# A change to a kernel

A Trainium2 kernel in Tile. Each change is traced through the code before it is run; then its result is given, and at the end why.

## The inputs

From the reference program:

~~~python
D_MODEL = 1024
BATCH = 1
SEQ = 1024
DEPTH = 2
GDN_HEADS = 4
GDN_DK = 128
GDN_DV = 128
CONV_WIDTH = 4
GDN_CHUNK = 64
ATT_HEADS = 4
ATT_DH = 128
IDX_HEADS = 4
IDX_DH = 64
TOPK_MAX = 256
Q_BLOCK = 128
GLA_HEADS = 4
GLA_DK = D_MODEL // 2 // GLA_HEADS
GLA_DV = D_MODEL // GLA_HEADS
GLA_RANK = 16
GLA_TAU = 16.0
GLA_CHUNK = 64
N_GROUPS = 4
EXPERTS_PER_GROUP = 8
N_EXPERTS = N_GROUPS * EXPERTS_PER_GROUP
TOP_K_EXPERTS = 2
D_EXPERT = 512
MOE_BLOCK = 128
ROPE_THETA = 10000.0
EPS = 1e-6
GDN_QK = GDN_HEADS * GDN_DK
GDN_V = GDN_HEADS * GDN_DV
ATT_W = ATT_HEADS * ATT_DH
EVEN_SPLITS = [GDN_QK, GDN_QK, GDN_V, GDN_V, GDN_HEADS, GDN_HEADS,
               ATT_W, ATT_W, ATT_W, IDX_HEADS * IDX_DH, IDX_DH, IDX_HEADS]
EVEN_IN = int(sum(EVEN_SPLITS))
EVEN_MIX = GDN_V + ATT_W
ODD_SPLITS = [GLA_HEADS * GLA_DK, GLA_HEADS * GLA_DK, GLA_HEADS * GLA_DV,
              GLA_HEADS * GLA_DV, GLA_RANK]
ODD_IN = int(sum(ODD_SPLITS))
ODD_MIX = GLA_HEADS * GLA_DV
~~~

The reference program's inputs, by name, type and shape:

~~~text
x: float32 [1, 1024, 1024]
c: float32 [1, 1024]
positions: int32 [1, 1024]
ada_w: float32 [2, 1024, 6144]
ada_b: float32 [2, 6144]
norm_mix: float32 [2, 1024]
norm_ffn: float32 [2, 1024]
even_w_in: float32 [1, 1024, 3916]
gdn_conv_w: float32 [1, 4, 1536]
gdn_a_log: float32 [1, 4]
gdn_dt_bias: float32 [1, 4]
gdn_out_norm: float32 [1, 128]
even_w_out: float32 [1, 1024, 1024]
gla_w_in: float32 [1, 1024, 3088]
gla_w_gate2: float32 [1, 16, 512]
gla_b_gate2: float32 [1, 512]
gla_out_norm: float32 [1, 256]
gla_w_out: float32 [1, 1024, 1024]
router_group_w: float32 [2, 1024, 4]
router_group_b: float32 [2, 4]
router_exp_w: float32 [2, 4, 1024, 8]
router_exp_b: float32 [2, 4, 8]
exp_w1: float32 [2, 32, 1024, 512]
exp_w3: float32 [2, 32, 1024, 512]
exp_w2: float32 [2, 32, 512, 1024]
final_norm: float32 [1024]
~~~

## The kernel

This version passes the check below. Parts that the changes do not touch are left out, as marked.

~~~python
import math
from contextlib import ExitStack
import numpy as np
import concourse.bass as bass
import concourse.tile as tile
from concourse import mybir
F32 = mybir.dt.float32
F32R = mybir.dt.float32r
BF = mybir.dt.bfloat16
I32 = mybir.dt.int32
I16 = mybir.dt.int16
U8 = mybir.dt.uint8
AF = mybir.ActivationFunctionType
OP = mybir.AluOpType
AX = mybir.AxisListType
PSUM = bass.MemoryType.PSUM
DRAM = bass.MemoryType.DRAM
P = 128
T = 1024
NT = T // P
D = 1024
KD = D // P
NE = 32
NX = 15
EPS = 1e-6
NEG = -1e30
F4 = [P, 4, P]
def bcast(ap, n):
    return bass.AP(tensor=ap.tensor, offset=ap.offset, ap=[[0, n]] + [list(x) for x in ap.ap])
def merge(gens):
    gens = list(gens)
    while gens:
        gens = [g for g in gens if next(g, g) is not g]
        yield
def chain(gens):
    for g in gens:
        yield from g
def take_turns(gens):
    gens = list(gens)
    while gens:
        g = gens.pop(0)
        if next(g, g) is not g:
            gens.append(g)
            yield
def run(gen):
    for _ in gen:
        pass
def as4(p):
    return p.rearrange("p (h t) -> p h t", h=4)
def col4(x):
    return x[:, :, None].to_broadcast(F4)
class Trunk:
    def __init__(self, tc, ctx, d, out):
        self.tc, self.nc, self.ctx, self.d, self.out = tc, tc.nc, ctx, d, out
        self.cp = ctx.enter_context(tc.tile_pool(name="const", bufs=1))
        self.dram = ctx.enter_context(tc.tile_pool(name="scratch", bufs=1, space=DRAM))
        v = tc.nc.vector
        self.tt, self.ts, self.stt, self.red = v.tensor_tensor, v.tensor_scalar, v.scalar_tensor_tensor, v.tensor_reduce
        self.act, self.mm, self.tr = tc.nc.scalar.activation, tc.nc.tensor.matmul, tc.nc.tensor.transpose
    def pool(self, st, name, bufs=1, **kw):
        return st.enter_context(self.tc.tile_pool(name=name, bufs=bufs, reuse_waits="tile", **kw))
    def psum(self, st, name):
        return self.pool(st, name, space=PSUM)
    def state(self):
        self.x1 = self.dram.tile([T, D], F32, name="x1")
        self.hbuf = self.dram.tile([T, D], F32, name="hbuf")
        self.ybuf = self.dram.tile([2 * T, D], F32, name="ybuf")
        self.x2 = self.dram.tile([T, D], F32, name="x2")
        self.obuf = self.dram.tile([T, D], F32, name="obuf")
    def mm3(self, ps, a, b, first, last):
        (ah, al), (bh, bl) = a, b
        self.mm(ps, ah, bh, start=first, stop=False)
        self.mm(ps, ah, bl, start=False, stop=False)
        self.mm(ps, al, bh, start=False, stop=last)
    def rsqrt(self, pool, out, ss, scale, eps, name):
        n = ss.shape[-1]
        y = pool.tile([P, n], F32, name=name + "y", bufs=2)
        t = pool.tile([P, n], F32, name=name + "t", bufs=2)
# ... lines 79 to 81 left out
        for _ in range(3):
            if n == 1:
                self.stt(t, out, y, out, op0=OP.mult, op1=OP.mult)
            else:
                self.tt(t, out, out, op=OP.mult)
                self.tt(t, t, y, op=OP.mult)
            self.ts(t, t, -0.5, 1.5, op0=OP.mult, op1=OP.add)
            self.tt(out, out, t, op=OP.mult)
    def four(self, p, lhs, rhs):
        for h in range(4):
            self.mm(p[:, h * P:(h + 1) * P], lhs[:, h], rhs[:, h], start=True, stop=True)
    def flip4(self, p, x):
        for h in range(4):
            self.tr(p[:, h * P:(h + 1) * P], x[:, h], self.ident)
    def constants(self):
        nc, cp, ts, tt = self.nc, self.cp, self.ts, self.tt
        with self.tc.tile_pool(name="cinit", bufs=1) as p:
            jp = p.tile([P, P], I32, name="jp")
            nc.gpsimd.iota(jp, pattern=[[1, P]], base=0, channel_multiplier=-1)
            row = p.tile([P, P], I32, name="row")
            col = p.tile([P, P], I32, name="col")
            nc.gpsimd.iota(row, pattern=[[0, P]], base=0, channel_multiplier=1)
            nc.gpsimd.iota(col, pattern=[[1, P]], base=0, channel_multiplier=0)
            self.ident, self.tri, self.low, self.upp = (cp.tile([P, P], F32, name=n) for n in ("ident", "tri", "low", "upp"))
            for t, op in ((self.ident, OP.is_equal), (self.tri, OP.is_ge), (self.low, OP.is_lt), (self.upp, OP.is_gt)):
                ts(t, jp, 0.0, None, op0=op)
            self.ones = cp.tile([P, P], F32, name="ones")
            nc.vector.memset(self.ones, 1.0)
            xr = p.tile([P, P], I32, name="xr")
            tt(xr, row, col, op=OP.bitwise_xor)
            xf = p.tile([P, P], F32, name="xf")
            nc.vector.tensor_copy(xf, xr)
            self.mU = cp.tile([P, 7, P], U8, name="mU")
            t = p.tile([P, P], F32, name="t")
# ... lines 116 to 122 left out
            ii = p.tile([P, 1], I32, name="ii")
            ts(ii, row[:, :1], 7, None, op0=OP.bitwise_and)
            iif = p.tile([P, 1], F32, name="iif")
            nc.vector.tensor_copy(iif, ii)
            ci = p.tile([P, 8], F32, name="ci")
# ... lines 128 to 130 left out
            self.io128 = cp.tile([P, P], BF, name="io128")
            nc.vector.tensor_copy(self.io128, col)
            self.io8, self.io8m, self.pcol = (cp.tile([P, n], F32, name=x) for n, x in ((8, "io8"), (8, "io8m"), (1, "pcol")))
# ... lines 134 to 136 left out
    def rope_tables(self, cp):
        nc, ts, stt = self.nc, self.ts, self.stt
        inv = (np.float32(1.0) / np.power(np.float32(10000.0), np.arange(0, 128, 2, dtype=np.float32) / np.float32(128))).astype(np.float32)
        self.cos = cp.tile([P, NT, 64], F32, name="cos")
        self.sin = cp.tile([P, NT, 64], F32, name="sin")
        with self.tc.tile_pool(name="rinit", bufs=1) as p:
            pos = p.tile([P, NT], I32, name="pos")
            nc.scalar.dma_start(pos, self.d["positions"].rearrange("b (i p) -> p (b i)", p=P))
            posf = p.tile([P, NT], F32, name="posf")
            nc.vector.tensor_copy(posf, pos)
            iv = p.tile([P, 64], F32, name="iv")
            for j in range(64):
                nc.gpsimd.memset(iv[:, j:j + 1], float(inv[j]))
            ang = p.tile([P, NT, 64], F32, name="ang")
# ... lines 151 to 155 left out
            for dst, sh, add in ((self.sin, 0.0, 0.0), (self.cos, 0.25, math.pi / 2)):
                n = p.tile([P, NT * 64], F32, name="n")
                r = p.tile([P, NT * 64], F32, name="r")
# ... lines 159 to 163 left out
                stt(r, n, -c3, r, op0=OP.mult, op1=OP.add)
                ts(r, r, add, 3.1415925, op0=OP.add, op1=OP.min)
                ts(r, r, -3.1415925, None, op0=OP.max)
                self.act(dst.rearrange("p a b -> p (a b)"), r, AF.Sin)
    def cond_setup(self):
        nc, cp = self.nc, self.cp
        c = cp.tile([P, KD], F32, name="ccol")
        nc.scalar.dma_start(c, self.d["c"].rearrange("b (k p) -> p (b k)", p=P))
        s = cp.tile([P, KD], F32, name="csil")
        self.act(s, c, AF.Silu)
        nc.vector.tensor_copy(self.cond, s[:, :, None].to_broadcast([P, KD, 32]))
        self.COL = {}
        self.mods = self.dram.tile([2, 6 * D], F32, name="mods")
    def ada_steps(self, rounds, wp, pp, load, wait):
        nc, cp = self.nc, self.cp
        n, total = 0, 2 * KD * len(rounds)
        w = load(0)
        for layer, g in rounds:
            bias = wp.tile([P, 512], F32, name="adab", bufs=1)
# ... lines 183 to 185 left out
            ps = pp.tile([P, 512], F32, name="ada", bufs=1)
            for k in range(KD):
                for u in range(2):
                    n += 1
                    ahead = load(n) if n < total else None
                    for j in range(2):
                        q = 32 * (2 * u + j)
# ... lines 193 to 198 left out
            self.tt(mr, ps, bias, op=OP.add)
            for _ in range(wait):
                yield
            if g:
# ... lines 203 to 206 left out
            pt = pp.tile([P, 512], F32, name="ada", bufs=1)
            for c in range(4):
                self.tr(pt[:, c * P:(c + 1) * P], mr[:, c * P:(c + 1) * P], self.ident)
            col = cp.tile([P, 4, 4], F32, name=f"col{layer}{g}")
            nc.vector.tensor_copy(col, pt.rearrange("p (c j r) -> p j c r", c=4, j=4)[:, :, :, 0])
            self.COL[layer, g] = col
    def ada_tile(self, i, rounds):
        (layer, g), (k, u) = rounds[i // (2 * KD)], divmod(i % (2 * KD), 2)
        c0 = g * 2048 + u * 1024
        return self.d["ada_w"][layer, k * P:(k + 1) * P, c0:c0 + 1024]
    def mod_col(self, layer, v):
        g, j = divmod(2 * v, 4)
        return self.COL[layer, g][:, j:j + 2].rearrange("p j c -> p (j c)")
    def mod_row(self, layer, v):
        return bcast(self.mods[layer, v * D:(v + 1) * D], P)
    def normalise(self, sp, xs, junk):
        n = len(xs)
        ss = sp.tile([P, n], F32, name="nss", bufs=2)
        rs = sp.tile([P, n], F32, name="nrs", bufs=2)
        for j, x in enumerate(xs):
            self.act(junk, x, AF.Square, accum_out=ss[:, j:j + 1])
        self.rsqrt(sp, rs, ss, 1.0 / D, EPS, "nr")
        for j, x in enumerate(xs):
            self.ts(x, x, rs[:, j:j + 1], None, op0=OP.mult)
    def mixer_norm(self, layer, get, sp, pp, tag, hh, hl):
        nc, act = self.nc, self.act
        gcol = sp.tile([P, KD], F32, name="gcol")
        nc.scalar.dma_start(gcol, self.d["norm_mix"][layer].rearrange("(k p) -> p k", p=P))
        a = sp.tile([P, KD], F32, name="acol")
        sh, sc = self.mod_col(layer, 0), self.mod_col(layer, 1)
        self.stt(a, sc, 1.0, gcol, op0=OP.add, op1=OP.mult)
        for i0 in range(0, NT, 2):
            for n, y in enumerate(get(i0)):
                i = i0 + n
                hf = sp.tile([P, KD, P], F32, name="nhf", bufs=2)
                for u in range(2):
                    pt = pp.tile([P, 512], F32, name=tag, bufs=2)
# ... lines 244 to 246 left out
                    for c in range(4):
                        k = u * 4 + c
                        if c % 2:
                            act(hf[:, k], pt[:, c * P:(c + 1) * P], AF.Identity, scale=a[:, k:k + 1], bias=sh[:, k:k + 1])
                        else:
                            self.ts(hf[:, k], pt[:, c * P:(c + 1) * P], a[:, k:k + 1], sh[:, k:k + 1], op0=OP.mult, op1=OP.add)
                sl = slice(i * P, (i + 1) * P)
# ... lines 254 to 256 left out
    def load_group(self, wp, w, c0, cols, width):
        v = w.rearrange("(k p) n -> p k n", p=P)
        hi = wp.tile([P, KD, width], F32R, name="whi", bufs=2)
        lo = wp.tile([P, KD, width], F32R, name="wlo", bufs=2)
        for h in range(4):
            ks = slice(2 * h, 2 * h + 2)
            raw = wp.tile([P, 2, width], F32, name="wraw", bufs=3)
            self.nc.sync.dma_start(raw[:, :, :cols], v[:, ks, c0:c0 + cols])
            self.act(hi[:, ks, :cols], raw[:, :, :cols], AF.Copy)
            self.tt(lo[:, ks, :cols], raw[:, :, :cols], hi[:, ks, :cols].bitcast(F32), op=OP.subtract)
        return hi, lo
    def tok_proj(self, pp, hT, w, i, cols):
        (hh, hl), (hi, lo) = hT, w
        ps = pp.tile([P, 512], F32, name="pj", bufs=3)
        sl = slice(i * P, (i + 1) * P)
        for k in range(KD):
            self.mm3(ps[:, :cols], (hh[:, k, sl], hl[:, k, sl]), (hi[:, k, :cols], lo[:, k, :cols]), k == 0, k == KD - 1)
        return ps
    def chan_proj(self, pp, hT, w, c, u):
        (hh, hl), (hi, lo) = hT, w
        ps = pp.tile([P, 512], F32, name="pj", bufs=3)
        sl, cc = slice(u * 512, (u + 1) * 512), slice(c * P, (c + 1) * P)
        for k in range(KD):
            self.mm3(ps, (hi[:, k, cc], lo[:, k, cc]), (hh[:, k, sl], hl[:, k, sl]), k == 0, k == KD - 1)
        return ps
    def load_cols(self, r, pp, tag, rows, n, dst):
        self.nc.scalar.dma_start(r, rows)
        pt = pp.tile([P, 512], F32, name=tag, bufs=2)
        self.tr(pt[:, :n], r, self.ident[:n, :n])
        self.nc.vector.tensor_copy(dst, pt[:, :n])
    def even_keep(self, st):
        nc = self.nc
        kp = self.pool(st, "keep0")
        self.cond = kp.tile([P, KD, 32], F32, name="cond")
        self.blk = kp.tile([P, 16], F32, name="blk")
        self.in8 = kp.tile([P, 8], F32, name="in8")
        self.at8 = kp.tile([P, 8], U8, name="at8")
        self.same8 = kp.tile([P, P], F32, name="same8")
        self.ab = kp.tile([P, NT, 8], F32, name="ab")
        self.gdec = {n: kp.tile([P, NT, 4], F32, name="g" + n) for n in ("g", "beta", "nbeta")}
        self.gexp = kp.tile([P, 3, NT, 4], F32, name="gexp")
        self.nm = {}
        for i in range(NT):
            S = (i + 1) * P
            self.nm[i] = kp.tile([P, S], BF, name=f"nm{i}")
# ... lines 302 to 305 left out
    def even_inproj(self):
# ... lines 307 to 309 left out
        self.qkvT = self.dram.tile([12, P, T], F32, name="qkvT")
        self.zs = self.dram.tile([T, 512], F32, name="zs")
        self.vb = self.dram.tile([T, 512], F32, name="vb")
        self.qbT = self.dram.tile([4, P, T], F32, name="qbT")
        self.kbT = self.dram.tile([4, P, T], F32, name="kbT")
        W = 324
# ... lines 316 to 320 left out
        pp = self.psum(s3, "psA")
        hT = hh, hl = hp.tile([P, KD, T], F32R, name="hh"), hp.tile([P, KD, T], F32R, name="hl")
# ... lines 323 to 325 left out
        for i in range(NT):
            x = xp.tile([P, D], F32, name=f"x{i}")
            nc.sync.dma_start(x, d["x"][0, i * P:(i + 1) * P, :])
            xs.append(x)
        junk = xp.tile([P, D], BF, name="junk")
        wide = {}
        def first(i):
            k, u = divmod(i, 2)
            if u == 0:
                wide[k] = wp.tile([P, KD * W], F32, name="aw", tag="wlo" if k % 2 else "whi", bufs=2)[:, :2048]
                nc.sync.dma_start(wide[k], d["ada_w"][0, k * P:(k + 1) * P, :2048])
            return wide[k][:, u * 1024:(u + 1) * 1024]
# ... lines 338 to 345 left out
        def later(i):
            x = ap_.tile([P, 1024], F32, name="adaw", bufs=2)
            nc.gpsimd.dma_start(x, self.ada_tile(i, rounds))
            return x
        ada = self.ada_steps(rounds, ap_, pp, later, 2)
        ip = self.pool(s2, "idx")
        iq = hp.tile([P, 3, T], F32, name="iT")
        wi = hp.tile([P, NT, 4], F32, name="wi")
        def rope(mk, x, o, i, H, E, step):
            cs = self.cos[:, i, None, None, ::step].to_broadcast([P, H, 2, E])
            sn = self.sin[:, i, None, None, ::step].to_broadcast([P, H, 2, E])
            b = mk([P, H, 2, E], "rb")
            tt(o, x, cs, op=OP.mult)
            tt(b, x, sn, op=OP.mult)
            tt(o[:, :, 0], o[:, :, 0], b[:, :, 1], op=OP.subtract)
            tt(o[:, :, 1], o[:, :, 1], b[:, :, 0], op=OP.add)
        def im(shape, name):
            return ip.tile(shape, F32, name=name, tag="im", bufs=3)
        for i in range(NT):
# ... lines 365 to 371 left out
            pt = pp.tile([P, 512], F32, name="tp", bufs=2)
# ... lines 373 to 380 left out
        def m2(shape, name):
            return sp.tile(shape, F32, name=name, tag="m2", bufs=4)
        def m4(shape, name):
            return sp.tile(shape, F32, name=name, tag="m4", bufs=3)
        def score(i):
            S = (i + 1) * P
            sc = m4([P, S], "sc")
            n = 1 if S <= 512 else 2
            for u in range(n):
                c = slice(u * S // n, (u + 1) * S // n)
                for h in range(4):
                    b = 64 * (h % 2)
                    ps = pp.tile([P, 512], F32, name="sc", bufs=2)
# ... lines 394 to 404 left out
        cw = sp.tile([P, 48], F32, name="cw")
# ... lines 406 to 429 left out
        for _ in self.select_keys(ep, score):
            next(cv)
        sel = self.select(ep)
        for n, _ in enumerate(cv):
# ... lines 434 to 449 left out
        def turn(a, dst, i):
            pt = pp.tile([P, 512], F32, name="tp", bufs=2)
            af = a.rearrange("p h u e -> p (h u e)")
            for c in range(2):
                self.tr(pt[:, c * P:(c + 1) * P], af[:, c * P:(c + 1) * P], self.ident)
            o = m2([P, 2, P], "qo")
            act(o, pt[:, :256].rearrange("p (c t) -> p c t", c=2), AF.Copy)
            nc.scalar.dma_start(dst[:, :, i * P:(i + 1) * P].rearrange("c p t -> p c t"), o)
# ... lines 458 to 477 left out
        def values():
            for u in range(2):
                wg = self.load_group(wp, w, 3080 + u * 256, 256, W)
                for i in range(NT):
                    ps = self.tok_proj(pj, hT, wg, i, 256)
                    o = wp.tile([P, 256], F32, name="vo", tag="wraw", bufs=3)
                    act(o, ps[:, :256], AF.Copy)
                    nc.scalar.dma_start(self.vb[i * P:(i + 1) * P, u * 256:u * 256 + 256], o)
                    yield
        return values(), st
    def select_keys(self, sp, score):
        ts = self.ts
        self.shi, self.slo = {}, {}
        for i in range(2, NT):
            S = (i + 1) * P
            self.shi[i] = sp.tile([P, S], I16, name=f"hi{i}")
            self.slo[i] = sp.tile([P, S], I16, name=f"lo{i}")
            u = score(i).bitcast(I32)
            t1, key = (sp.tile([P, T], I32, name=n, tag="t4", bufs=2)[:, :S] for n in ("skt", "skk"))
# ... lines 497 to 503 left out
    def select(self, sp):
        nc, tt, ts, stt = self.nc, self.tt, self.ts, self.stt
        hi, lo = self.shi, self.slo
        def t4(S, name, dt=F32):
            return sp.tile([P, T], dt, name=name, tag="t4", bufs=2)[:, :S]
        def t2(S, name, dt=BF):
            return sp.tile([P, T], dt, name=name, tag="t2", bufs=2)[:, :S]
        def search(eng, ids):
            n = len(ids)
            tgt, cnt, cand, ge, ph, pl, need, up = (sp.tile([P, n], F32, name=x + eng)
                                                    for x in ("tgt", "cnt", "cand", "ge", "ph", "pl", "need", "up"))
            def count(src, j, c):
                S = src.shape[-1]
                jk = sp.tile([P, T], U8, name="jk" + eng)
                if eng == "v":
                    ts(jk[:, :S], src, c[:, j:j + 1], 0.0, op0=OP.is_ge, op1=OP.add, accum_out=cnt[:, j:j + 1])
                else:
                    self.act(jk[:, :S], src, AF.Sign, bias=c[:, j:j + 1], accum_out=cnt[:, j:j + 1])
            def above(dst, p, step):
                if eng == "v":
                    o = ts(dst, p, step, None, op0=OP.add)
                else:
                    o = ts(dst, p, -1.0, 0.5 - step, op0=OP.mult, op1=OP.add)
                self.tc.keep_in_program_order(o)
            def bits(src, p):
                nc.vector.memset(p, -32768.0)
                for b in range(15, -1, -1):
                    bit = float(1 << b)
                    above(cand, p, bit)
                    for j, i in enumerate(ids):
                        count(src[i], j, cand)
                    tt(ge, cnt, tgt, op=OP.is_ge)
                    stt(p, ge, bit, p, op0=OP.mult, op1=OP.add)
                    yield
# ... lines 538 to 545 left out
            else:
                for j, i in enumerate(ids):
                    S = (i + 1) * P
                    ts(tgt[:, j:j + 1], cnt[:, j:j + 1], -1.0, 512.0 - 2 * S, op0=OP.mult, op1=OP.add)
            for j, i in enumerate(ids):
                S = (i + 1) * P
# ... lines 552 to 557 left out
            for j, i in enumerate(ids):
                S = (i + 1) * P
# ... lines 560 to 572 left out
    def decay(self, sp, pp):
        nc, d, tt, ts, act = self.nc, self.d, self.tt, self.ts, self.act
        al, db = (sp.tile([P, 4], F32, name=n) for n in ("al", "db"))
# ... lines 576 to 579 left out
        y, e, u, r = (sp.tile(sm, F32, name="s" + n) for n in ("y", "e", "u", "r"))
# ... lines 581 to 601 left out
        ps = pp.tile([P, 512], F32, name="tp", bufs=2)
# ... lines 603 to 605 left out
    def even_mix(self, values, held):
# ... lines 607 to 609 left out
        with ExitStack() as st:
            dp = self.pool(st, "gdn")
            pg = self.psum(st, "psG")
            pre = {}
            def prep(i):
                def g_ps():
                    return pg.tile([P, 512], F32, name=f"g{i % 2}", bufs=2)
                def t4(name):
                    return dp.tile(F4, F32, name=name, bufs=2)
                qkv = dp.tile([P, 12, P], F32, name="qkv", bufs=2)
                nc.sync.dma_start(qkv, self.qkvT[:, :, i * P:(i + 1) * P].rearrange("c p t -> p c t"))
                ss = dp.tile([P, 8], F32, name="ss", bufs=2)
                rr = dp.tile([P, 8], F32, name="rr", bufs=2)
# ... lines 623 to 637 left out
                G = t4("Y")
# ... lines 639 to 646 left out
                DM = t4("DM")
# ... lines 648 to 650 left out
                DB = t4("DB")
                nc.gpsimd.tensor_tensor(DB, DM, col4(nbeta[:, i]), op=OP.mult)
                yield
                kqT = dp.tile([P, 4, 2, P], F32, name="kqT", bufs=2)
# ... lines 655 to 660 left out
                N, A = t4("N"), t4("A")
# ... lines 662 to 670 left out
                M = t4("Y")
                nc.gpsimd.tensor_tensor(M.rearrange("p h (b c) -> p h b c", c=8), N.rearrange("p h (b c) -> p h b c", c=8),
                                        self.blk[:, None, :, None].to_broadcast(b8), op=OP.mult)
                C = dp.tile([P, 4, 8], F32, name="C", bufs=2)
# ... lines 675 to 677 left out
                R = dp.tile([P, 4, 8, 8], F32, name="R8", bufs=2)
# ... lines 679 to 683 left out
                W8 = dp.tile([P, 4, 8, 8], F32, name="W8", bufs=2)
                act(W8, p[:, :256].rearrange("p (h c k) -> p h c k", h=4, c=8), AF.Copy)
                X = dp.tile([P, 4, 8], F32, name="X8", bufs=2)
                u = dp.tile([P, 4, 8], F32, name="u8", bufs=2)
# ... lines 688 to 696 left out
                for l in range(3, 7):
# ... lines 698 to 703 left out
                    Y = t4("Y")
# ... lines 705 to 710 left out
                pre[i] = v, kn, kqT, A, V
            run(merge([values, prep(0), prep(1)]))
            held.close()
            self.stream_pools(0)
            gp = self.pool(st, "att")
            kv = self.pool(st, "kv")
            pp = self.psum(st, "psB")
            kbT = kv.tile([P, 4, T], F32, name="kbT")
            vb = kv.tile([P, NT, 512], F32, name="vb")
            gn = kv.tile([P, P], F32, name="gn")
            nc.scalar.dma_start(gn, bcast(d["gdn_out_norm"][0], P))
            S = kv.tile(F4, F32, name="S")
            nc.gpsimd.memset(S, 0.0)
            def step(i, oc):
                def s_ps():
                    return pp.tile([P, 512], F32, name="st", bufs=1)
                def t4(name):
                    return gp.tile(F4, F32, name=name)
                v, kd, kqT, A, V = pre.pop(i)
                p1 = s_ps()
                self.four(p1, kqT[:, :, 0], S)
                r = t4("r")
                tt(r, as4(p1), col4(E[:, 0, i]), op=OP.mult)
                tt(r, v, r, op=OP.subtract)
                yield
                p2 = s_ps()
                self.four(p2, kqT[:, :, 1], S)
                o = t4("o")
                tt(o, as4(p2), col4(E[:, 0, i]), op=OP.mult)
                yield
                p3 = s_ps()
                self.four(p3, V, r)
                vn = t4("vn")
                tt(vn, as4(p3), col4(beta[:, i]), op=OP.mult)
                yield
                p5 = s_ps()
                self.four(p5, kd, vn)
                tt(S, S, col4(E[:, 2, i]), op=OP.mult)
                tt(S, S, as4(p5), op=OP.add)
                yield
                p4 = s_ps()
                self.four(p4, A, vn)
                tt(o, o, as4(p4), op=OP.add)
                z = t4("z")
                nc.sync.dma_start(z.rearrange("p h t -> p (h t)"), self.zs[i * P:(i + 1) * P, :])
                nc.gpsimd.tensor_tensor(z, z, gn[:, None, :].to_broadcast(F4), op=OP.mult)
                yield
                tt(r, o, o, op=OP.mult)
                ss = gp.tile([P, 4], F32, name="oss")
                rr = gp.tile([P, 4], F32, name="orr")
                self.red(ss, r, axis=AX.X, op=OP.add)
                self.rsqrt(gp, rr, ss, 1.0 / P, EPS, "go")
                tt(o, o, col4(rr), op=OP.mult)
                tt(as4(oc[:, :512]), o, z, op=OP.mult)
                yield
            def head(i, h, oc, qT, ta, tb):
                n = (i + 1) * P
                scale = P ** -0.5
                nch = 1 if n <= 512 else 2
                w = n // nch
                L = gp.tile([P, T], F32, name="L", bufs=2)
                mx = gp.tile([P, 4], F32, name="mx", bufs=2)
                for c in range(nch):
                    p = ta[0].tile([P, 512], F32, name=ta[1], bufs=ta[2])
                    mm(p[:, :w], qT[:, h], kbT[:, h, c * w:(c + 1) * w], start=True, stop=True)
                    nc.vector.tensor_tensor_reduce(L[:, c * w:(c + 1) * w], p[:, :w], self.nm[i][:, c * w:(c + 1) * w], 1.0,
                                                   -3e38, op0=OP.add, op1=OP.max, accum_out=mx[:, c:c + 1])
                    yield
                if nch == 2:
                    tt(mx[:, 0:1], mx[:, 0:1], mx[:, 1:2], op=OP.max)
                ts(mx[:, 2:3], mx[:, 0:1], -scale, None, op0=OP.mult)
                act(L[:, :n], L[:, :n], AF.Exp, scale=scale, bias=mx[:, 2:3], accum_out=mx[:, 3:4])
                yield
                PT = gp.tile([P, NT, P], F32, name="PT", bufs=2)
                for j0 in range(0, i + 1, 4):
                    jn = min(4, i + 1 - j0)
                    p = tb[0].tile([P, 512], F32, name=tb[1], bufs=tb[2])
                    for j in range(jn):
                        tr(p[:, j * P:(j + 1) * P], L[:, (j0 + j) * P:(j0 + j + 1) * P], self.ident)
                    act(PT[:, j0:j0 + jn], p[:, :jn * P].rearrange("p (j t) -> p j t", j=jn), AF.Copy)
                    yield
                po = ta[0].tile([P, 512], F32, name=ta[1], bufs=ta[2])
                for j in range(i + 1):
                    mm(po[:, :P], PT[:, j], vb[:, j, h * P:(h + 1) * P], start=(j == 0), stop=(j == i))
                nc.vector.reciprocal(mx[:, 3:4], mx[:, 3:4])
                ts(oc[:, 512 + h * P:512 + (h + 1) * P], po[:, :P], mx[:, 3:4], None, op0=OP.mult)
                yield
            def attend(i, oc, ta, tb):
                sl = slice(i * P, (i + 1) * P)
                nc.sync.dma_start(kbT[:, :, sl], self.kbT[:, :, sl].rearrange("h p t -> p h t"))
                nc.sync.dma_start(vb[:, i], self.vb[sl, :])
                qT = gp.tile(F4, F32, name="qT", bufs=2)
                nc.sync.dma_start(qT, self.qbT[:, :, sl].rearrange("h p t -> p h t"))
                for h in range(4):
                    yield from head(i, h, oc, qT, ta, tb)
            def pair_out(a):
                oc = [gp.tile([P, D], F32, name="oc", bufs=2) for _ in range(2)]
                for n in range(2):
                    yield from step(a + n, oc[n])
                for n in range(2):
                    yield from attend(a + n, oc[n], (pp, "at", 2), (pp, "tp", 1))
                    nc.sync.dma_start(self.obuf[(a + n) * P:(a + n + 1) * P, :], oc[n])
            for a in range(0, NT - 2, 2):
                if a == 4:
                    self.wout = self.load_out(d["even_w_out"][0])
                run(merge([pair_out(a), take_turns([prep(a + 2), prep(a + 3)])]))
            a = NT - 2
            oc = [gp.tile([P, D], F32, name="oc", bufs=2) for _ in range(2)]
            run(merge([chain([step(a, oc[0]), step(a + 1, oc[1])]),
                       attend(a, oc[0], (pp, "at", 2), (pp, "tp", 1)), attend(a + 1, oc[1], (pg, "g0", 2), (pg, "g1", 2))]))
            for n in range(2):
                nc.sync.dma_start(self.obuf[(a + n) * P:(a + n + 1) * P, :], oc[n])
    def stream_pools(self, layer):
        self.rst = ExitStack()
        kp = self.kp = self.pool(self.rst, f"kp{layer}", side="right")
        self.wst = ExitStack()
        self.rawp = self.pool(self.wst, f"raw{layer}", side="right")
        self.wts = kp.tile([P, NT, 2], F32, name="wts")
        self.R = kp.tile([P, NT, NE], F32, name="R")
        self.AUX = kp.tile([P, NT, NE, 3], BF, name="AUX")
        self.base = kp.tile([P, NT + 1, NE], F32, name="base")
    def raw(self):
        return self.rawp.tile([P, 2048], F32, name="raw", bufs=5)
    def load_out(self, w_out):
        v = w_out.rearrange("(k p) n -> p k n", p=P)
        raw = []
        for c in range(KD // 2):
            r = self.raw()
            self.nc.sync.dma_start(r.rearrange("p (k n) -> p k n", k=2), v[:, 2 * c:2 * c + 2])
            raw.append(r)
        return raw
    def tail_setup(self, layer, st, raw, xin):
        nc, d = self.nc, self.d
        wp = self.pool(st, "wout")
        self.tp = sp = self.pool(st, "tail")
        self.layer, self.xin = layer, xin
        self.wh = wp.tile([P, KD, D], F32R, name="woh")
        self.wl = wp.tile([P, KD, D], F32R, name="wol")
# ... lines 849 to 852 left out
        self.gt, self.a, self.sh = (wp.tile([P, D], F32, name=n) for n in ("gtm", "af", "shf"))
# ... lines 854 to 856 left out
        g = sp.tile([P, D], F32, name="tx", bufs=2)
        nc.scalar.dma_start(g, bcast(d["norm_ffn"][layer], P))
        self.stt(self.a, self.a, 1.0, g, op0=OP.add, op1=OP.mult)
        self.wr = wp.tile([P, KD, 96], F32, name="wr")
# ... lines 861 to 864 left out
        self.rbias = wp.tile([P, 36], F32, name="rbias")
# ... lines 866 to 868 left out
        tok = wp.tile([P, NT, 2], I32, name="tok")
# ... lines 870 to 872 left out
        self.tlo = wp.tile([P, NT], F32, name="tlo")
# ... lines 874 to 876 left out
        self.lgb = wp.tile([P, NT, 36], F32, name="lgb")
    def tail_in(self, pp, i, oc):
        sp = self.tp
        x = sp.tile([P, D], F32, name="tx", bufs=2)
        self.nc.sync.dma_start(x, self.xin[i * P:(i + 1) * P, :])
        oh = sp.tile([P, KD, P], F32R, name="oh", bufs=2)
        ol = sp.tile([P, KD, P], F32R, name="ol", bufs=2)
        for u in range(2):
            p = pp.tile([P, 512], F32, name="tp", bufs=2)
            us = slice(u * 4, u * 4 + 4)
            for c in range(4):
                self.tr(p[:, c * P:(c + 1) * P], oc[:, (u * 4 + c) * P:(u * 4 + c + 1) * P], self.ident)
            self.act(oh[:, us], as4(p), AF.Copy)
            self.tt(ol[:, us], as4(p), oh[:, us].bitcast(F32), op=OP.subtract)
        return x, oh, ol
    def tail_project(self, pp, i, x, oh, ol):
        nc, sp, tt = self.nc, self.tp, self.tt
        m = sp.tile([P, D], F32, name="tm")
        for u in range(2):
            us = slice(u * 512, (u + 1) * 512)
            p = pp.tile([P, 512], F32, name="op", bufs=2)
# ... lines 898 to 901 left out
        tt(x, x, m, op=OP.add)
        nc.sync.dma_start(self.x1[i * P:(i + 1) * P, :], x)
        ss = sp.tile([P, 1], F32, name="tss")
        rs = sp.tile([P, 1], F32, name="trs")
        self.act(m, x, AF.Square, accum_out=ss)
        self.rsqrt(sp, rs, ss, 1.0 / D, EPS, "tr")
        h = sp.tile([P, KD, P], F32, name="th", bufs=2)
        self.stt(m, x, rs, self.a, op0=OP.mult, op1=OP.mult)
        tt(h.rearrange("p k q -> p q k"), m.rearrange("p (q k) -> p q k", k=KD),
           self.sh.rearrange("p (q k) -> p q k", k=KD), op=OP.add)
        nc.sync.dma_start(self.hbuf[i * P:(i + 1) * P, :], h.rearrange("p k q -> p (k q)"))
        self.th = h
        yield
    def tail_route(self, pp, i, h):
        sp = self.tp
        hT = sp.tile([P, KD, P], F32, name="thT")
        for u in range(2):
            p = pp.tile([P, 512], F32, name="tq", bufs=1)
# ... lines 920 to 922 left out
        p = pp.tile([P, 512], F32, name="tq", bufs=1)
# ... lines 924 to 928 left out
    def route(self, pp, i0, n):
        nc, tt, ts, stt, red, act = self.nc, self.tt, self.ts, self.stt, self.red, self.act
        rp = self.tp
        ii = slice(i0, i0 + n)
        lg = self.lgb[:, ii]
        def t(shape, name):
            return rp.tile([P, n] + shape, F32, name=name)
        def first_max(x, w, name):
            m, ix = t([], name + "m"), t([], name + "i")
            e, oh = t([w], name + "t"), t([w], name + "o")
            red(m, x, axis=AX.X, op=OP.max)
            tt(e, x, m[:, :, None].to_broadcast([P, n, w]), op=OP.is_equal)
            tt(e, e, self.io8m[:, None, :w].to_broadcast([P, n, w]), op=OP.mult)
            red(ix, e, axis=AX.X, op=OP.min)
            ts(ix, ix, 99.0, None, op0=OP.add)
            tt(oh, self.io8[:, None, :w].to_broadcast([P, n, w]), ix[:, :, None].to_broadcast([P, n, w]), op=OP.is_equal)
            return m, oh
        G = lg[:, :, 0:4]
# ... lines 947 to 962 left out
        ps = pp.tile([P, 512], F32, name="tq", bufs=1)
# ... lines 964 to 988 left out
    def tail(self, pp, get):
        def first(i):
            yield from get(i)
            self.cur = self.tail_in(pp, i, self.oc)
        run(first(0))
        late = None
        for i in range(NT):
            cur = self.cur
            run(merge([self.tail_project(pp, i, *cur)] + ([first(i + 1)] if i + 1 < NT else [])))
            if late is not None:
                self.tail_route(pp, i - 1, late)
            late = self.th
        self.tail_route(pp, NT - 1, late)
    def moe(self, layer):
        nc, tc, d = self.nc, self.tc, self.d
        tt, ts, stt, act, mm, tr = self.tt, self.ts, self.stt, self.act, self.mm, self.tr
        with ExitStack() as st:
# ... lines 1006 to 1009 left out
            gt = kp.tile([P, D], F32, name="gtf")
            nc.scalar.dma_start(gt, self.mod_row(layer, 5))
            xgs = [kp.tile([P, D], F32, name=f"xg{n}") for n in range(2)]
# ... lines 1013 to 1016 left out
            yix, tix = (kp.tile([P, NE], I32, name=n) for n in ("yix", "tix"))
            def split(raw):
                out = []
                for u in range(2):
                    us = slice(u * 1024, (u + 1) * 1024)
                    h = wp.tile([P, 1024], F32R, name="mhi", bufs=9)
                    l = wp.tile([P, 1024], F32R, name="mlo", bufs=9)
                    act(h, raw[:, us], AF.Copy)
                    tt(l, raw[:, us], h.bitcast(F32), op=OP.subtract)
                    out.append((h, l))
                return out
            def weights(e, n):
                out = []
                r0 = (layer * NE + e) * P
                for u in range(2):
                    r = self.raw()
                    nc.sync.dma_start(r, rows[n][r0:r0 + P, u * 2048:(u + 1) * 2048])
                    out += split(r)
                return out
            def places(R, aux, iy, it):
                p = pp.tile([P, 512], F32, name="ix", bufs=1)
                for i in range(NT):
                    m = sp.tile([P, P], BF, name="oneh", bufs=6)
                    ts(m, self.io128, R(i), None, op0=OP.is_equal)
                    mm(p[:, :3], m, aux(i), start=(i == 0), stop=(i == NT - 1))
                c = sp.tile([P, 4], F32, name="pc", bufs=2)
                nc.vector.tensor_copy(c[:, :3], p[:, :3])
                stt(c[:, 0:1], c[:, 0:1], 32.0, c[:, 1:2], op0=OP.mult, op1=OP.add)
                ts(c[:, 2:3], c[:, 2:3], -2.0 ** 21, 2.0 ** 21, op0=OP.mult, op1=OP.add)
                tt(iy, c[:, 0:1], c[:, 2:3], op=OP.add)
                ts(it, iy, 1, None, op0=OP.logical_shift_right)
            def gather(it, xg):
                nc.gpsimd.indirect_dma_start(out=xg, out_offset=None, in_=self.hbuf,
                                             in_offset=bass.IndirectOffsetOnAxis(ap=it, axis=0),
                                             bounds_check=T - 1, oob_is_err=False)
            def tokens(xg):
                xh = sp.tile([P, KD, P], F32R, name="xh", bufs=2)
                xl = sp.tile([P, KD, P], F32R, name="xl", bufs=2)
                for u in range(2):
                    p = pp.tile([P, 512], F32, name="tp", bufs=2)
                    for c in range(4):
                        k = u * 4 + c
                        tr(p[:, c * P:(c + 1) * P], xg[:, k * P:(k + 1) * P], self.ident)
                    us = slice(u * 4, u * 4 + 4)
                    act(xh[:, us], as4(p), AF.Copy)
                    tt(xl[:, us], as4(p), xh[:, us].bitcast(F32), op=OP.subtract)
                return xh, xl
            def up(x, w):
                xh, xl = x
                p = pp.tile([P, 512], F32, name="h", bufs=3)
                for k in range(KD):
                    ks = slice((k % 2) * 512, (k % 2 + 1) * 512)
                    hi, lo = w[k // 2]
                    self.mm3(p, (xh[:, k], xl[:, k]), (hi[:, ks], lo[:, ks]), k == 0, k == KD - 1)
                return p
            def gated(p1, p3):
                s = sp.tile([P, 512], F32, name="s1", bufs=2)
                act(s, p1, AF.Silu)
                hd = sp.tile(F4, F32, name="hd", bufs=2)
                v = "p (q k) -> p q k"
                tt(hd.rearrange("p k q -> p q k"), s.rearrange(v, k=4), p3.rearrange(v, k=4), op=OP.mult)
                return hd
            def hidden(hd):
                p = pp.tile([P, 512], F32, name="tp", bufs=2)
                self.flip4(p, hd)
                hh = sp.tile(F4, F32R, name="hh", bufs=2)
                hl = sp.tile(F4, F32R, name="hl", bufs=2)
                act(hh, as4(p), AF.Copy)
                tt(hl, as4(p), hh.bitcast(F32), op=OP.subtract)
                return hh, hl
            def down(h, w, iy):
                hh, hl = h
                y = sp.tile([P, D], F32, name="y", bufs=2)
                for u in range(2):
                    us = slice(u * 512, (u + 1) * 512)
                    p = pp.tile([P, 512], F32, name="y", bufs=2)
                    for k in range(4):
                        hi, lo = w[k]
                        self.mm3(p, (hh[:, k], hl[:, k]), (hi[:, us], lo[:, us]), k == 0, k == 3)
                    tt(y[:, us], p, gt[:, us], op=OP.mult)
                return nc.gpsimd.indirect_dma_start(out=self.ybuf, out_offset=bass.IndirectOffsetOnAxis(ap=iy, axis=0),
                                                    in_=y, in_offset=None, bounds_check=2 * T - 1, oob_is_err=False)
            def at(e):
                places(lambda i: self.R[:, i, e:e + 1], lambda i: self.AUX[:, i, e], yix[:, e:e + 1], tix[:, e:e + 1])
                gather(tix[:, e:e + 1], xgs[e % 2])
# ... lines 1102 to 1123 left out
            b = kp.tile([P, 1], F32, name="blk")
            nc.vector.memset(b, 0.0)
            with tc.For_i(0, nv, 1) as _:
                def f(shape, name, dt=F32):
                    return sp.tile(shape, dt, name=name)
# ... lines 1129 to 1141 left out
                def loop_weights(n):
                    out = []
                    for u in range(2):
                        r = self.raw()
                        nc.gpsimd.indirect_dma_start(out=r, out_offset=None, in_=half[n],
                                                     in_offset=bass.IndirectOffsetOnAxis(ap=wrow[:, u:u + 1], axis=0))
                        out += split(r)
                    return out
# ... lines 1150 to 1173 left out
    def overflow(self, kp, sp):
        nc, tt, ts = self.nc, self.tt, self.ts
        xb, xc = (kp.tile([P, NE], F32, name=n) for n in ("xb", "xc"))
        self.ioe = kp.tile([P, NE], F32, name="ioe")
        nc.vector.tensor_copy(self.ioe, self.io128[:, :NE])
        xi = kp.tile([P, NE], I32, name="xi")
        n = kp.tile([P, 1], I32, name="nx")
# ... lines 1181 to 1188 left out
    def combine(self, sp, i):
        yt = sp.tile([P, 2, D], F32, name="yt", bufs=2)
        self.nc.sync.dma_start(yt, self.ybuf[i * 2 * P:(i + 1) * 2 * P, :].rearrange("(p k) d -> p k d", k=2))
        x = sp.tile([P, D], F32, name="xr", bufs=3)
        self.nc.sync.dma_start(x, self.x1[i * P:(i + 1) * P, :])
        self.stt(x, yt[:, 0], self.wts[:, i, 0:1], x, op0=OP.mult, op1=OP.add)
        self.stt(x, yt[:, 1], self.wts[:, i, 1:2], x, op0=OP.mult, op1=OP.add)
        return x
    def odd_inproj(self):
# ... lines 1198 to 1200 left out
        self.gv = self.dram.tile([T, D], F32, name="gv")
        self.gr = self.dram.tile([T, D], F32, name="gr")
        gq, gk = (self.dram.tile([4, P, T], F32, name=n) for n in ("gq", "gk"))
        self.gatt, self.gqe, self.gkd = (self.dram.tile([NT, P, 512], F32, name=n) for n in ("gatt", "gqe", "gkd"))
        self.geb = self.cp.tile([P, NT, 4], F32, name="geb")
        W = 260
        C = 1.0 / 16.0
        with ExitStack() as st:
# ... lines 1209 to 1211 left out
            hT = hh, hl = hp.tile([P, KD, T], F32R, name="hh"), hp.tile([P, KD, T], F32R, name="hl")
            bT = hp.tile([P, 4, T], F32, name="bT")
            glr = hp.tile([P, NT, 16], F32, name="glr")
            def post_r(sp, u, i, ps):
                n = 260 if u < 3 else 244
                z = sp.tile([P, 260], F32, name="z", bufs=2)
                act(z[:, :n], ps[:, :n], AF.Silu)
                nc.scalar.dma_start(self.gr[i * P:(i + 1) * P, u * 260:u * 260 + n], z[:, :n])
            s2 = ExitStack()
            xp = self.pool(s2, "x1p")
            junk = xp.tile([P, D], BF, name="junk")
            def get(i):
                xs = []
                for j in range(i, i + 2):
                    x = self.combine(xp, j)
                    nc.sync.dma_start(self.x2[j * P:(j + 1) * P, :], x)
                    xs.append(x)
                self.normalise(xp, xs, junk)
                return xs
# ... lines 1231 to 1242 left out
            gl = sp.tile([16, T], F32, name="gl")
            for u in range(2):
                p = pp.tile([P, 512], F32, name="tp", bufs=2)
# ... lines 1246 to 1248 left out
            w2 = sp.tile([16, 512], F32, name="w2")
            nc.scalar.dma_start(w2, d["gla_w_gate2"][0])
            bc = sp.tile([P, 4], F32, name="bc")
            self.load_cols(sp.tile([4, P], F32, name="lcr"), pp, "tp", d["gla_b_gate2"][0].rearrange("(c p) -> c p", p=P), 4, bc)
            one = sp.tile([P, T], BF, name="restart")
            nc.gpsimd.memset(one, 1.0)
            nc.gpsimd.memset(one.rearrange("p (i t) -> p i t", i=NT)[:, :, 0], 0.0)
            def decay():
                for c in range(4):
                    y = sp.tile([P, T], F32, name="ly", bufs=2)
                    e = sp.tile([P, T], F32, name="le", bufs=2)
                    for u in range(2):
                        p = pp.tile([P, 512], F32, name="tp", bufs=2)
# ... lines 1262 to 1269 left out
            def qk():
                for dst, c0, scale in ((gq, 0, P ** -0.5), (gk, 512, 1.0)):
                    for g in range(2):
                        wg = self.load_group(wp, w, c0 + g * 256, 256, W)
                        for c in range(2):
                            xc = sp.tile([P, T], F32, name="xc", bufs=2)
                            for u in range(2):
                                ps = self.chan_proj(pp, hT, wg, c, u)
                                act(xc[:, u * 512:(u + 1) * 512], ps, AF.Copy, scale=scale)
                                yield
                            nc.sync.dma_start(dst[g * 2 + c], xc)
            run(merge([qk(), decay()]))
            def vr():
                for u in range(4):
                    wg = self.load_group(wp, w, 1024 + u * 256, 256, W)
                    for i in range(NT):
                        ps = self.tok_proj(pp, hT, wg, i, 256)
                        o = sp.tile([P, 256], F32, name="vo", bufs=2)
# ... lines 1288 to 1295 left out
            def intra(i):
                sl = slice(i * P, (i + 1) * P)
                def t4(name, bufs=2):
                    return sp.tile(F4, F32, name=name, bufs=bufs)
                def a_ps():
                    return pp.tile([P, 512], F32, name="a", bufs=3)
# ... lines 1302 to 1310 left out
                for l in range(7):
                    s = 1 << l
                    n = 4 * 64 // s
                    def halves(x):
                        x = x.rearrange("p h (m u s) -> p (h m) u s", u=2, s=s)
                        return x[:, :, 0], x[:, :, 1]
                    E, F = t4("E"), t4("F")
# ... lines 1318 to 1345 left out
            def intras():
                for i in range(0, NT, 2):
                    yield from merge([intra(i), intra(i + 1)])
            run(merge([vr(), intras()]))
    def odd_mix(self):
        nc, d = self.nc, self.d
        tt, stt, act, mm = self.tt, self.stt, self.act, self.mm
        with ExitStack() as st:
# ... lines 1354 to 1356 left out
            gn = kp.tile([P, 256], F32, name="gn")
            nc.scalar.dma_start(gn, bcast(d["gla_out_norm"][0], P))
            S = kp.tile([P, 4, 256], F32, name="S")
# ... lines 1360 to 1362 left out
            def out(i):
                at, eq, kd = (gp.tile(F4, F32, name=n, bufs=2) for n in ("at", "eq", "kd"))
                for x, src in ((at, self.gatt), (eq, self.gqe), (kd, self.gkd)):
                    nc.sync.dma_start(x.rearrange("p h t -> p (h t)"), src[i])
                v = gp.tile(h4, F32, name="v", bufs=2)
                z = gp.tile(h4, F32, name="z")
# ... lines 1369 to 1372 left out
                ss = gp.tile([P, 4], F32, name="ss", bufs=2)
                rr = gp.tile([P, 4], F32, name="rr", bufs=2)
                oc = gp.tile([P, D], F32, name="oc", bufs=2)
                po = []
                for u in range(2):
                    p = pp.tile([P, 512], F32, name="o", bufs=2)
# ... lines 1379 to 1385 left out
                for u in range(2):
                    p = pp.tile([P, 512], F32, name="s", bufs=1)
# ... lines 1388 to 1400 left out
    def even_tail(self):
        nc = self.nc
        with ExitStack() as st:
            pp = self.psum(st, "psC")
            self.tail_setup(0, st, self.wout, self.d["x"][0])
            def out(i):
                oc = self.tp.tile([P, D], F32, name="oc", bufs=2)
                nc.sync.dma_start(oc, self.obuf[i * P:(i + 1) * P, :])
                self.oc = oc
                yield
            self.tail(pp, out)
_INS = ["x", "c", "positions", "ada_w", "ada_b", "norm_mix", "norm_ffn", "even_w_in", "gdn_conv_w", "gdn_a_log", "gdn_dt_bias",
        "gdn_out_norm", "even_w_out", "gla_w_in", "gla_w_gate2", "gla_b_gate2", "gla_out_norm", "gla_w_out", "router_group_w",
        "router_group_b", "router_exp_w", "router_exp_b", "exp_w1", "exp_w3", "exp_w2", "final_norm"]
def layer0_mixer(k):
    with ExitStack() as st:
        k.even_keep(st)
        k.cond_setup()
        k.constants()
        k.even_mix(*k.even_inproj())
    k.even_tail()
def final(k):
    with ExitStack() as st:
        fp = k.pool(st, "fin")
        fn = fp.tile([P, D], F32, name="fng")
        k.nc.scalar.dma_start(fn, bcast(k.d["final_norm"], P))
        for i in range(NT):
            x = k.combine(fp, i)
            ss = fp.tile([P, 1], F32, name="fss", bufs=2)
            rs = fp.tile([P, 1], F32, name="frs", bufs=2)
            o = fp.tile([P, D], F32, name="fo", bufs=2)
# ... lines 1432 to 1436 left out
def trunk_kernel(tc, d, out):
    with ExitStack() as ctx:
        k = Trunk(tc, ctx, d, out)
        k.state()
        layer0_mixer(k)
        k.moe(0)
        k.odd_inproj()
        k.stream_pools(1)
        k.odd_mix()
        k.moe(1)
        final(k)
def kernel(**inputs):
# ... lines 1449 to 1452 left out
    for name in _INS:
        a = np.ascontiguousarray(inputs[name])
        arrays[f"in_{name}_dram"] = a
        d[name] = nc.dram_tensor(f"in_{name}_dram", a.shape, mybir.dt.from_np(a.dtype), kind="ExternalInput").ap()
    out = nc.dram_tensor("out_0_dram", (1, T, D), F32, kind="ExternalOutput").ap()
# ... lines 1458 to 1462 left out
~~~

## The check

Each version is built for the chip and then run in the instruction-level simulator with its race detector on. The run must end, and the outputs must be finite and agree with the reference within bounds. A version can fail by a data race, a semaphore race, a deadlock, NaN or inf, wrong values, a read of memory that it has not written, or a refusal by the build. The simulator fills memory that was never written with NaN and refuses most reads of bytes that still belong to an earlier tile. Tile gives a tile its slot at its first write; tiles of one tag take their slots in the order in which the code first writes them, while other ready work may be reordered; a deadlock over slots is found when the kernel is built. The race detector takes semaphore waits and drains, with what follows from them, as order. Queue order serves between TensorE's matmuls and transposes, except in the row-tile case below; on another engine it does not order a compute instruction's write after an earlier compute instruction's read, whatever the distance. It also counts as data races, when nothing orders them, two engines on one PSUM bank and 32-partition quadrant, reads included; two matmuls from different row tiles of one tiling mode into one bank and quadrant; and two Pool instructions in which different Q7 cores both read or both write the same 16 partitions, the cores being counted from each operand's start partition. A wait on an engine's compute instruction covers its earlier compute instructions. Most reads of SBUF or PSUM bytes last written under another tensor's name are refused, padding included.

## Change 1, to the kernel above

~~~diff
--- before.py
+++ after.py
@@ -35,13 +35,16 @@
 def chain(gens):
     for g in gens:
         yield from g
-def take_turns(gens):
-    gens = list(gens)
+def take_turns(gens, n=2):
+    wait = list(gens)
+    gens = [wait.pop(0) for _ in range(min(n, len(wait)))]
     while gens:
         g = gens.pop(0)
         if next(g, g) is not g:
             gens.append(g)
             yield
+        elif wait:
+            gens.insert(0, wait.pop(0))
 def run(gen):
     for _ in gen:
         pass
@@ -795,31 +798,26 @@
                 nc.vector.reciprocal(mx[:, 3:4], mx[:, 3:4])
                 ts(oc[:, 512 + h * P:512 + (h + 1) * P], po[:, :P], mx[:, 3:4], None, op0=OP.mult)
                 yield
-            def attend(i, oc, ta, tb):
+            def heads(i, oc, ta, tb):
                 sl = slice(i * P, (i + 1) * P)
                 nc.sync.dma_start(kbT[:, :, sl], self.kbT[:, :, sl].rearrange("h p t -> p h t"))
                 nc.sync.dma_start(vb[:, i], self.vb[sl, :])
                 qT = gp.tile(F4, F32, name="qT", bufs=2)
                 nc.sync.dma_start(qT, self.qbT[:, :, sl].rearrange("h p t -> p h t"))
-                for h in range(4):
-                    yield from head(i, h, oc, qT, ta, tb)
-            def pair_out(a):
-                oc = [gp.tile([P, D], F32, name="oc", bufs=2) for _ in range(2)]
-                for n in range(2):
-                    yield from step(a + n, oc[n])
-                for n in range(2):
-                    yield from attend(a + n, oc[n], (pp, "at", 2), (pp, "tp", 1))
-                    nc.sync.dma_start(self.obuf[(a + n) * P:(a + n + 1) * P, :], oc[n])
-            for a in range(0, NT - 2, 2):
+                return [head(i, h, oc, qT, ta, tb) for h in range(4)]
+            A0, A1 = ((pp, "at", 2), (pp, "tp", 1)), ((pg, "g0", 2), (pg, "g1", 2))
+            for a in range(0, NT, 2):
                 if a == 4:
                     self.wout = self.load_out(d["even_w_out"][0])
-                run(merge([pair_out(a), take_turns([prep(a + 2), prep(a + 3)])]))
-            a = NT - 2
-            oc = [gp.tile([P, D], F32, name="oc", bufs=2) for _ in range(2)]
-            run(merge([chain([step(a, oc[0]), step(a + 1, oc[1])]),
-                       attend(a, oc[0], (pp, "at", 2), (pp, "tp", 1)), attend(a + 1, oc[1], (pg, "g0", 2), (pg, "g1", 2))]))
-            for n in range(2):
-                nc.sync.dma_start(self.obuf[(a + n) * P:(a + n + 1) * P, :], oc[n])
+                oc = [gp.tile([P, D], F32, name="oc", bufs=2) for _ in range(2)]
+                steps = chain([step(a, oc[0]), step(a + 1, oc[1])])
+                if a + 2 < NT:
+                    run(merge([steps, take_turns(heads(a, oc[0], *A0) + heads(a + 1, oc[1], *A0)),
+                               take_turns([prep(a + 2), prep(a + 3)])]))
+                else:
+                    run(merge([steps, take_turns(heads(a, oc[0], *A0)), take_turns(heads(a + 1, oc[1], *A1))]))
+                for n in range(2):
+                    nc.sync.dma_start(self.obuf[(a + n) * P:(a + n + 1) * P, :], oc[n])
     def stream_pools(self, layer):
         self.rst = ExitStack()
         kp = self.kp = self.pool(self.rst, f"kp{layer}", side="right")
~~~

### Trace

1. The diff, in its order.
 - `take_turns(gens, n=2)`: at most n generators are active. When one ends, `gens.insert(0, wait.pop(0))` starts the next. Python control only, so it alters emission order.
 - `attend` becomes `heads`: the same DMAs into `kbT`, `vb` and `qT` (tag "qT", two slots), now issued when the function is called. It returns a list of four `head` generators.
 - `pair_out` and the separate last pair go. One loop `for a in range(0, NT, 2)` covers a = 0, 2, 4, 6, with `A0` = PSUM tags "at" (2) and "tp" (1) of `pp`, and `A1` = "g0" (2) and "g1" (2) of `pg`.
 - For a < 6: steps, `take_turns` over eight heads, and two preps are merged. For a = 6: steps and two `take_turns`, each over four heads.
 - The `obuf` stores move behind the merged run. Among the tags touched: "oc", "qT", "L", "mx", "PT" (two slots each) in `gp`; "at", "tp", "st" in `pp`; "g0", "g1" in `pg`.

2. `take_turns` by hand with eight heads. `wait` holds 8, and `gens` gets head 0 and head 1. Turn 1 advances head 0, which is appended; turn 2 advances head 1. When head 0 ends, the `elif` puts head 2 in front and the loop runs it without a yield in between. No more than two are active. With two preps, `wait` is empty after the first line and the behaviour is the old alternation, so prep pacing is unchanged.

3. DMAs in `heads`. For a = 2, `heads(2)` and `heads(3)` both run before any head: `kbT[:, :, 256:384]`, `kbT[:, :, 384:512]`, `vb[:, 2]`, `vb[:, 3]`, and two qT tiles. Head 2 reads `kbT[:, h, 0:384]`, whose bytes were written by the DMAs for blocks 0, 1 and 2. The write of block 3 touches other bytes. Does qT run out? Two slots serve two live tiles. For a = 4 the first qT write waits for the four heads of block 2, all emitted earlier. No wait points forward here.

4. `step` beside the heads. Before, `pair_out` gave one `step` yield per merge round while the preps advanced; now `steps` does so. `pre.pop(a)` and `pre.pop(a+1)` occur in the same rounds relative to prep, so prep's two-slot tags are freed as before. The tile "st" has one slot, and each p1 to p5 is read by a VectorE instruction in the same section in which it is written. The `oc` columns 0:512 come from `step` and 512: from the heads, so each byte is written before the store. The emission order that matters to prep is kept.

5. Pairs a = 0, 2, 4: eight heads, two active. Live L tiles: two, for two slots. Head 2's `L` is first written by its `tensor_tensor_reduce`, emitted after head 0's last read of its L (the transposes) and after its final `ts` on mx. PT likewise: head 0's last PT read is in its `po` matmuls. Each "at" tile is written and read within one section, and "tp" too. Every slot wait of the heads' tags therefore points back to code emitted earlier, and no cycle arises among them for these three pairs.

6. Pair a = 6, the last: `run(merge([steps, take_turns(heads(a, ...)), take_turns(heads(a + 1, ...))]))`. Each `take_turns` holds two active heads, so four heads are open together: H60, H61 from block 6 and H70, H71 from block 7. Tags "L", "mx" and "PT" have two slots. Is that only a stall, or a cycle?

7. Emission by rounds. n = 896 for block 6 and 1024 for block 7, so `nch` = 2 for both, and `range(0, i + 1, 4)` gives j0 = 0 and 4 for i = 6 and i = 7.
 - Round 1: H60 c=0 (first write of L #1), H70 c=0 (L #2).
 - Round 2: H61 c=0 (L #3), H71 c=0 (L #4).
 - Rounds 3 and 4: c=1 of each.
 - Rounds 5 and 6: the `Exp` activations.
 - Round 7: H60 and H70 j0=0. Round 8: H61 and H71 j0=0. Round 9: H60 and H70 j0=4. Round 10: H61 and H71 j0=4.
 L #3 needs the slot of #1 or #2, and the last read of each by `tr(p[...], L[...], self.ident)` is in round 9.

8. Other ready work may be reordered, so round 9 might still be reached ahead of L #3. Test for H60. Its c=1 matmul takes the third "at" tile: the first was freed by H60's c=0 read, so that works; the second is H61's c=0 product, held unread because its reader writes L #3. H60's `Exp` and j0=0 transposes can run; the "tp" tile is copied to PT and freed. The j0=4 transposes of H60 first write the third "tp" tile. The second "tp" tile is H61's j0=0, and tiles of one tag are first written in code order. Its writer transposes H61's L, which is L #3, still without a slot.

9. The cycle through block 6: L #3 waits for the release of L #1; that waits for H60's j0=4 transposes; those wait behind H61's j0=0 tile of tag "tp"; that one waits for L #3. The other candidate slot is L #2, held by H70. Its j0=4 transposes first write the third "g1" tile, behind H71's j0=0 tile, which reads L #4. L #4 is first written after L #3, as the same tag "L". Two slots in "g1" do not help, because the order of first writes blocks and not the count.

10. Could the mx or PT tags release anything sooner? mx has the same two slots and its tiles live until the `ts` into `oc`, later still. PT is first written in round 7, after the block has formed. Freeing any L requires a round 9 transpose, so no reordering escapes. In the old code the last pair had one head per block open: two L for two slots.

11. Remaining places. `A1` uses `pg` after all preps have ended, on the same tags and shape as before. `load_out` is still called at a = 4. The final `obuf` DMAs read `oc`, fully written by then. Operands keep their engines and shapes.

12. Forecast: the last pair opens four heads against two slots of L and mx, and the order of "tp" and "g1" makes the wait circular on every schedule. It should be met when the build schedules the kernel, before any simulated race or value. The partly omitted prep does not enter into it.

Verdict before the run: it deadlocks (chance of passing: 4 in 100).

### Result

The version deadlocked.

~~~text
DeadlockException: Deadlock detected!
Tile raw_9741 (needed by I-9742, InstDMACopy from kernel.py::1031) is waiting for a slot of tag 'raw' (without tag= or offset=, a tile's tag is its name) of pool 'raw0' (bufs=5); all of that tag's slots are held by raw_7180, raw_7182, raw_7184, raw_7186, raw_9731.
Tile L_7983 (needed by I-7987, InstCustomDveAnt from kernel.py::779) is waiting for a slot of tag 'L' (without tag= or offset=, a tile's tag is its name) of pool 'att' (bufs=2); all of that tag's slots are held by L_7966, L_7971.
Tile mx_7984 (needed by I-7987, InstCustomDveAnt from kernel.py::779) is waiting for a slot of tag 'mx' (without tag= or offset=, a tile's tag is its name) of pool 'att' (bufs=2); all of that tag's slots are held by mx_7967, mx_7972.
Tile at_8151 (needed by I-8152, InstMatmult from kernel.py::797) is waiting for a slot of tag 'at' (without tag= or offset=, a tile's tag is its name) of pool 'psB' (bufs=2); all of that tag's slots are held by at_7985, at_8013.
Tile g0_8161 (needed by I-8162, InstMatmult from kernel.py::797) is waiting for a slot of tag 'g0' (without tag= or offset=, a tile's tag is its name) of pool 'psG' (bufs=2); all of that tag's slots are held by g0_7990, g0_8016.
If the tiles on a line above must be live at the same time, raise bufs= for their tag or give some of them another tag.
  line 1456, in kernel: with tile.TileContext(nc) as tc:
~~~

## Trying a fix

Steps 6 to 9 found this. `L_7983` and `mx_7984` are H61's; `L_7966` and `L_7971`, with their `mx`, are H60's and H70's. The `at`, `g0` and `raw` lines follow from that block. The repair must open one head per block in the last pair.

~~~diff
--- before.py
+++ after.py
@@ -816,5 +816,5 @@
                                take_turns([prep(a + 2), prep(a + 3)])]))
                 else:
-                    run(merge([steps, take_turns(heads(a, oc[0], *A0)), take_turns(heads(a + 1, oc[1], *A1))]))
+                    run(merge([steps, take_turns(heads(a, oc[0], *A0), 1), take_turns(heads(a + 1, oc[1], *A1), 1)]))
                 for n in range(2):
                     nc.sync.dma_start(self.obuf[(a + n) * P:(a + n + 1) * P, :], oc[n])
~~~

With n = 1 each block of the last pair keeps one head open, so two live tiles meet two slots of `L`, `mx` and `PT`, and every slot wait points back to code emitted earlier. No memory is added. The `raw` wait should go, since `tail_setup` can then consume the loaded weights. The remaining risk is a fault in the first three pairs, with two interleaved heads on one `tp` slot, that the deadlock hid. Chance of passing: 91 in 100.

The patched version passed the check.

The run confirms that one open head per block ends the deadlock; the patched version was not run on a chip. The patch cures the fault and gives up alternating two heads of one block in the last pair. "The repair must open one head per block" is too strong: a single `take_turns` over both blocks' heads would also keep two open, and more slots of "L", "mx" and "PT" are another place to mend, if the pool has the room, which the printed lines do not show. That `tail_setup` frees the `raw` tiles is inferred, since the lines in it that would read them are left out; the passing run fits it.

## Why change 1 failed

The rule that decides the case is that a tile waiting for a slot gets it only when a holder's last use has run, and neither that use nor anything it depends on may itself wait for the waiting tile. It comes from Tile's slots, given at the first write, and from the stated code order of first writes within a tag. Before the change, `yield from head(i, h, oc, qT, ta, tb)` kept one head per block open.

On a chip. The build stops while the instructions are being ordered, so no program exists and nothing reaches a chip.

The trace in hindsight. The forecast was right, by a real cause. Steps 6 to 9 decided it and hold: four open heads, two slots, and first writes in code order. Step 2 has a harmless slip: with two preps, `wait` is emptied by the second line of `take_turns`, not the first.

Step 10 stopped at mx living "later still" and did not follow the ring through `po` and the "at" slots, which the message prints: a first head frees mx only after its `po` product, whose tile waits for slots held by score chunks that the second head cannot read without its own mx. The "tp" ring is not named there, though the first heads' L tiles still being held fits it.

Step 5's clearance of pairs a = 0, 2 and 4 is borne out for the check: the patched version keeps them unchanged and passes.

To carry over. When interleaving is widened, add up the generators open at once across all merged groups and compare with the slots of every tag they share; then follow each held tile to its last use and ask which slots that use, and what it depends on, still need.
